# A change to a kernel

A Trainium2 kernel in Tile. Each change is traced through the code before it is run; then its result is given, and at the end why.

## The inputs

From the reference program:

~~~python
D_MODEL = 1024
BATCH = 1
SEQ = 256
DEPTH = 1
N_HEADS_ATT = 8
HEAD_DIM_ATT = 64
ATT_WIDTH = N_HEADS_ATT * HEAD_DIM_ATT
MOBA_BLOCK = 256
MOBA_TOPK = 3
MOBA_QCHUNK = 16
N_HEADS_RW = 8
HEAD_DIM_RW = 64
RW_WIDTH = N_HEADS_RW * HEAD_DIM_RW
DECAY_LORA = 64
ICLR_LORA = 64
VMIX_LORA = 32
RW_SHIFT_WIDTH = 3 * RW_WIDTH + DECAY_LORA + ICLR_LORA
IN_WIDTHS = (ATT_WIDTH, ATT_WIDTH, ATT_WIDTH, ATT_WIDTH, RW_SHIFT_WIDTH, RW_WIDTH, D_MODEL, D_MODEL)
D_IN = 4 * ATT_WIDTH + RW_SHIFT_WIDTH + RW_WIDTH + 2 * D_MODEL
RMS_EPS = 1e-6
GN_EPS = 64e-5
L2_EPS = 1e-12
NEG_INF = -1e30
kernel_name = "hybrid_moba_rwkv7_gated_block"
_drawn_inputs = setup_inputs
def setup_inputs(seed: int = 0) -> dict:
    key = jax.random.key(seed)
    ks = jax.random.split(key, 24)
    f32 = jnp.float32
    L, D, Lv = DEPTH, D_MODEL, DEPTH - 1
    def nrm(k, shape, scale):
        return jax.random.normal(k, shape, f32) * scale
    return {
        "x": nrm(ks[0], (BATCH, SEQ, D), 1.0),
        "norm_pre": 1.0 + nrm(ks[1], (L, D), 0.05),
        "norm_post": 1.0 + nrm(ks[2], (L, D), 0.05),
        "w_in": nrm(ks[3], (L, D, D_IN), D ** -0.5),
        "rw_mu": jax.random.uniform(ks[4], (L, RW_SHIFT_WIDTH), f32, 0.0, 1.0),
        "rw_w0": jax.random.uniform(ks[5], (L, RW_WIDTH), f32, -6.0, 0.5),
        "rw_w_up": nrm(ks[6], (L, DECAY_LORA, RW_WIDTH), 0.1 * DECAY_LORA ** -0.5),
        "rw_a0": nrm(ks[7], (L, RW_WIDTH), 0.5),
        "rw_a_up": nrm(ks[8], (L, ICLR_LORA, RW_WIDTH), 0.5 * ICLR_LORA ** -0.5),
        "rw_k_k": 0.85 + nrm(ks[9], (L, RW_WIDTH), 0.05),
        "rw_k_a": 1.0 + nrm(ks[10], (L, RW_WIDTH), 0.05),
        "rw_r_k": nrm(ks[11], (L, RW_WIDTH), 0.1),
        "rw_ln_g": 1.0 + nrm(ks[12], (L, RW_WIDTH), 0.05),
        "rw_ln_b": nrm(ks[13], (L, RW_WIDTH), 0.02),
        "rw_vmix_down": nrm(ks[14], (Lv, D, VMIX_LORA), D ** -0.5),
        "rw_vmix_mu": jax.random.uniform(ks[15], (Lv, VMIX_LORA), f32, 0.0, 1.0),
        "rw_vmix_up": nrm(ks[16], (Lv, VMIX_LORA, RW_WIDTH), 0.5 * VMIX_LORA ** -0.5),
        "rw_vmix0": nrm(ks[17], (Lv, RW_WIDTH), 0.5),
        "w_up_att": nrm(ks[18], (L, ATT_WIDTH, D), ATT_WIDTH ** -0.5),
        "w_up_rw": nrm(ks[19], (L, RW_WIDTH, D), RW_WIDTH ** -0.5),
        "w_out": nrm(ks[20], (L, D, D), D ** -0.5),
    }
def setup_inputs(seed=0):
    import zlib
    import numpy as np
    out = dict(_drawn_inputs(seed))
    spreads = {}
    factors = {'rw_w_up': 8.0, 'rw_ln_b': 4.428}
    for name, (base, spread) in spreads.items():
        noise = np.random.default_rng([zlib.crc32(name.encode()), seed]).standard_normal(out[name].shape)
        drawn = base * np.exp(spread * noise) if base else spread * noise
        out[name] = __import__('jax').numpy.asarray(drawn.astype(out[name].dtype))
    for name, factor in factors.items():
        out[name] = (out[name] * factor).astype(out[name].dtype)
    return out
~~~

## The kernel

This version passes the check below. Lines that stand in the diff are not repeated here, as marked.

~~~python
from contextlib import ExitStack
import concourse.bass as bass
import concourse.tile as tile
from concourse import mybir
from concourse.masks import make_identity
from concourse._compat import with_exitstack
F32 = mybir.dt.float32
F32R = mybir.dt.float32r
I32 = mybir.dt.int32
AF = mybir.ActivationFunctionType
ALU = mybir.AluOpType
PSUM = bass.MemoryType.PSUM
DRAM = bass.MemoryType.DRAM
P = 128
T = 256
D = 1024
KD = D // P
NP = 4
C = 64
NCH = T // C
DECAY_SCALE = 0.6065306597126334
RMS_EPS = 1e-6
GN_EPS = 64e-5
BIG = 1e33
DMA_SLOTS, SUB_STEPS = 3, 2
LOOKAHEAD = 3
PV_NPRE, PV_MU, PV_W0, PV_A0, PV_KK, PV_KA, PV_RK, PV_LNG, PV_LNB = 0, 8, 21, 25, 29, 33, 37, 41, 45
PV_N = 49
@with_exitstack
def block_kernel(ctx: ExitStack, tc: tile.TileContext, x, wp, pv, lora, npost, out, dbg=None):
    nc = tc.nc
    const = ctx.enter_context(tc.tile_pool(name="const", bufs=1))
    wraw_p = ctx.enter_context(tc.tile_pool(name="wraw", bufs=4))
    whi_p = ctx.enter_context(tc.tile_pool(name="whi", bufs=3))
    wlo_p = ctx.enter_context(tc.tile_pool(name="wlo", bufs=3))
    tmp = ctx.enter_context(tc.tile_pool(name="tmp", bufs=2))
    ps_mm = ctx.enter_context(tc.tile_pool(name="ps_mm", bufs=3, space=PSUM))
    ps_sm = ctx.enter_context(tc.tile_pool(name="ps_sm", bufs=5, space=PSUM))
    dram = ctx.enter_context(tc.tile_pool(name="dscratch", bufs=1, space=DRAM))
    def mmps():
        return ps_mm.tile([P, 512], F32, name="mmps")
    def smps():
        return ps_sm.tile([P, 512], F32, name="smps")
    def ct(shape, name, dt=F32):
        return const.tile(shape, dt, name=name)
    def tt(shape, name, dt=F32, bufs=None):
        return tmp.tile(shape, dt, name=name, **({} if bufs is None else {"bufs": bufs}))
    def tg():
# ... lines 49 to 63 stand in the diff
    make_identity(nc, ident)
    eps_rms = ct([P, 1], "eps_rms")
    nc.gpsimd.memset(eps_rms, RMS_EPS)
    eps_gn = ct([P, 1], "eps_gn")
    nc.gpsimd.memset(eps_gn, GN_EPS)
    onesb = ct([P, P], "onesb")
    nc.gpsimd.memset(onesb, 0.0)
    nc.gpsimd.memset(onesb[0:64, 0:64], 1.0)
    nc.gpsimd.memset(onesb[64:128, 64:128], 1.0)
    cent = ct([P, 64], "cent")
    for h in range(2):
        nc.gpsimd.tensor_scalar(out=cent[64 * h:64 * h + 64, :], in0=ident[64 * h:64 * h + 64, 64 * h:64 * h + 64],
                                scalar1=1.0, scalar2=-1.0 / 64, op0=ALU.mult, op1=ALU.add)
    msk = ct([P, P], "msk")
    nc.gpsimd.memset(msk, 1.0)
    for h in range(2):
        nc.gpsimd.affine_select(out=msk[64 * h:64 * h + 64, 0:64], in_=msk[64 * h:64 * h + 64, 0:64], pattern=[[1, 64]],
                                compare_op=ALU.is_gt, fill=0.0, base=0, channel_multiplier=-1)
        nc.gpsimd.affine_select(out=msk[64 * h:64 * h + 64, 64:128], in_=msk[64 * h:64 * h + 64, 64:128], pattern=[[1, 64]],
                                compare_op=ALU.is_ge, fill=0.0, base=0, channel_multiplier=-1)
    rst = ct([P, T], "rst")
    nc.gpsimd.memset(rst, 1.0)
    nc.gpsimd.memset(rst.rearrange("p (c t) -> p c t", c=NCH)[:, :, 0:1], 0.0)
    dist = ct([P, T], "dist")
    nc.gpsimd.iota(dist, pattern=[[-1, T]], base=P, channel_multiplier=1, allow_small_or_imprecise_dtypes=True)
    nc.gpsimd.affine_select(out=dist, in_=dist, pattern=[[-1, T]], compare_op=ALU.is_ge, fill=BIG, base=P, channel_multiplier=1)
    qsc = ct([P, NP], "qsc")
    for h in range(8):
        nc.gpsimd.memset(qsc[64 * (h % 2):64 * (h % 2) + 64, h // 2:h // 2 + 1], -0.125 * 2.0 ** (h + 1))
    omu = ct([P, 13], "omu")
    nc.vector.tensor_scalar(out=omu, in0=pvt[:, PV_MU:PV_MU + 13], scalar1=-1.0, scalar2=1.0, op0=ALU.mult, op1=ALU.add)
    oka = ct([P, 4], "oka")
# ... lines 96 to 110 stand in the diff
        nc.tensor.matmul(out=o, lhsT=lh, rhs=rh, start=first, stop=False)
        nc.tensor.matmul(out=o, lhsT=lh, rhs=rl, start=False, stop=False)
# ... lines 113 to 138 stand in the diff
        for k in range(KD):
            mm3(ps[:, 0:T], hi[:, k * P:(k + 1) * P], lo[:, k * P:(k + 1) * P], hh[:, k, :], hl[:, k, :], k == 0, k == KD - 1)
        return ps[:, 0:T]
    def shift(ps, m, dst):
        nc.scalar.activation(out=dst, in_=ps, func=AF.Identity, scale=omu[:, m:m + 1])
        nc.vector.scalar_tensor_tensor(out=dst[:, 1:T], in0=ps[:, 0:T - 1], scalar=pvc(PV_MU, m), in1=dst[:, 1:T],
# ... lines 145 to 162 stand in the diff
    nc.gpsimd.memset(X64[96:128, :, :, 0:32], 0.0)
    wda = ct([P, T], "wda")
    sgs, aas = [], []
    def c4(ap):
        return ap.rearrange("p (c t) -> p c t", c=NCH)
    def lora_phase():
        ps = proj_tile()
        shift(ps, 12, wda)
        nc.scalar.activation(out=wda[0:64, :], in_=wda[0:64, :], func=AF.Tanh)
        for p in range(NP):
            pl = smps()
            nc.tensor.matmul(out=pl[:, 0:T], lhsT=lor[0:64, p * P:(p + 1) * P], rhs=wda[0:64, :], start=True, stop=True)
            sg = tt([P, T], "sg", bufs=4)
            nc.scalar.activation(out=sg, in_=pl[:, 0:T], func=AF.Sigmoid, bias=pvc(PV_W0, p))
            pa = smps()
            nc.tensor.matmul(out=pa[:, 0:T], lhsT=lor[64:128, p * P:(p + 1) * P], rhs=wda[64:128, :], start=True, stop=True)
            aa = tt([P, T], "aa", bufs=4)
            nc.scalar.activation(out=aa, in_=pa[:, 0:T], func=AF.Sigmoid, bias=pvc(PV_A0, p))
            sgs.append(sg)
            aas.append(aa)
    ks, rs_, vs = [None] * NP, [None] * NP, [None] * NP
    def k_phase(p):
        ps = proj_tile()
        k = tt([P, T], "k")
        shift(ps, 4 + p, k)
        ks[p] = k
    def r_phase(p):
        ps = proj_tile()
        r = tt([P, T], "r")
        shift(ps, p, r)
        rs_[p] = r
    def v_phase(p):
        ps = proj_tile()
        v = tt([P, T], "v")
        shift(ps, 8 + p, v)
        vs[p] = v
    def pair_phase(p):
        cs = tg()
        nc.vector.tensor_tensor_scan(out=cs, data0=rst, data1=sgs[p], initial=0.0, op0=ALU.mult, op1=ALU.add)
        Gl = tt([P, NCH, C + 1], "Gl")
        nc.gpsimd.memset(Gl[:, :, 0:1], 1.0)
        nc.scalar.activation(out=Gl[:, :, 1:C + 1], in_=c4(cs), func=AF.Exp, scale=-DECAY_SCALE)
        nc.gpsimd.tensor_copy(out=Gc[:, p], in_=Gl[:, :, C:C + 1])
        gi = tg()
        nc.scalar.activation(out=gi, in_=cs, func=AF.Exp, scale=DECAY_SCALE)
        yield
        k2 = tg()
        nc.scalar.activation(out=k2, in_=ks[p], func=AF.Square, scale=pvc(PV_KK, p))
        pn = smps()
        nc.tensor.matmul(out=pn[:, 0:T], lhsT=onesb, rhs=k2, start=True, stop=True)
        rn = tg()
        nc.vector.tensor_scalar(out=rn, in0=pn[:, 0:T], scalar1=1e-24, scalar2=None, op0=ALU.max)
        nc.vector.reciprocal(out=rn, in_=rn)
        kap = tg()
        nc.scalar.activation(out=kap, in_=ks[p], func=AF.Identity, scale=pvc(PV_KK, p))
        km = tg()
# ... lines 219 to 235 stand in the diff
        pb = smps()
        nc.tensor.matmul(out=pb[:, 0:T], lhsT=onesb, rhs=rk, start=True, stop=True)
        nc.vector.tensor_tensor(out=bonv[:, p, :], in0=pb[:, 0:T], in1=vs[p], op=ALU.mult)
        yield
        pvv = smps().rearrange("p (c n) -> p c n", c=8)
        for c in range(NCH):
            nc.tensor.matmul(out=pvv[64:128, c, :], lhsT=vs[p][0:64, c * C:(c + 1) * C], rhs=cent[0:64, :], start=True, stop=True)
# ... lines 243 to 260 stand in the diff
            sl = slice(64 * h, 64 * h + 64)
            ps = p4(smps())
            for p in range(NP):
                nc.tensor.transpose(out=ps[:, p, :], in_=BK[sl, p, c, C * h:C * h + P], identity=ident[sl, sl])
            nc.scalar.copy(out=BKt[:, c, h], in_=ps)
    def inverse_phase():
        dn = dram.tile([64, 32, 32], F32, name="dn")
        dx = dram.tile([64, 32, 32], F32, name="dx")
        dt_ = dram.tile([64, 32, 32], F32, name="dt")
# ... lines 270 to 276 stand in the diff
        nc.gpsimd.memset(tb, 0.0)
        nc.gpsimd.memset(tb.rearrange("b s t -> b (s t)")[:, 0:1024:33], 1.0)
        for c in range(DMA_SLOTS):
            if c < NCH - 1:
                bkt_phase(c)
            yield
        for s in range(31):
            n = 31 - s
            pr = tg()[0:64, 0:n * (s + 1)].rearrange("b (t j) -> b t j", j=s + 1)
            nc.vector.tensor_tensor(out=pr, in0=fl[:, s, s + 1:32].unsqueeze(2).broadcast_to([64, n, s + 1]),
                                    in1=tb[:, s, 0:s + 1].unsqueeze(1).broadcast_to([64, n, s + 1]), op=ALU.mult)
            nc.vector.tensor_tensor(out=tb[:, s + 1:32, 0:s + 1], in0=tb[:, s + 1:32, 0:s + 1], in1=pr, op=ALU.add)
            if s % SUB_STEPS == SUB_STEPS - 1:
                yield
        xb = tt([P, 32, 32], "slot")[0:64]
        nc.scalar.copy(out=xb, in_=tb.rearrange("b t j -> b j t"))
        nc.scalar.dma_start(out=dx, in_=xb)
        nc.scalar.dma_start(out=dt_, in_=tb)
        for q in range(4):
            o = 32 * (q % 2)
            nc.scalar.dma_start(out=X64[32 * q:32 * q + 32, :, :, o:o + 32].rearrange("s p c t -> s (p c) t"),
                                in_=dx[16 * q:16 * q + 16].rearrange("b s t -> s b t"))
            if q % 2 == 0:
                nc.scalar.dma_start(out=X64[32 * q:32 * q + 32, :, :, 32:64].rearrange("s p c t -> s (p c) t"),
                                    in_=dt_[16 * q:16 * q + 16].rearrange("b s t -> s b t"))
        for _ in range(DMA_SLOTS):
            yield
        yps = smps().rearrange("p (q c n) -> p q c n", q=NP, c=NCH)
# ... lines 305 to 311 stand in the diff
        nc.vector.tensor_copy(out=ysb[96:128], in_=yps[96:128])
        yield
        xps = smps().rearrange("p (q c n) -> p q c n", q=NP, c=NCH)
        for p in range(NP):
            for c in range(NCH):
                for r0 in (0, 64):
                    nc.tensor.matmul(out=xps[r0:r0 + 32, p, c, :], lhsT=ysb[r0 + 32:r0 + 64, p, c, :],
                                     rhs=X64[r0 + 32:r0 + 64, p, c, 32:64], start=True, stop=True)
# ... lines 320 to 338 stand in the diff
        yield
# ... lines 340 to 366 stand in the diff
    yah = ct([P, NP, T], "yah", F32R)
    yal = ct([P, NP, T], "yal", F32R)
    def av_phase():
        pa = [mmps(), mmps()]
        for b in range(4):
            hi, lo = wblock()
            for i in range(2):
                for kk in range(2):
                    k = 2 * b + kk
                    ts = slice(i * P, (i + 1) * P)
                    wsl = slice(kk * 512, (kk + 1) * 512)
                    mm = [(hh, hi), (hl, hi), (hh, lo)]
                    for n, (a, w) in enumerate(mm):
                        nc.tensor.matmul(out=pa[i], lhsT=a[:, k, ts], rhs=w[:, wsl], start=(k == 0 and n == 0), stop=(k == KD - 1 and n == 2))
            if b < 3:
                yield
        for i in range(2):
            nc.scalar.copy(out=vtk[:, i, :], in_=pa[i])
        yield
    att_o = {}
    lgs, pts = {}, {}
    def att_scores(h):
        p, sl = h // 2, slice(64 * (h % 2), 64 * (h % 2) + 64)
        s = smps()
        nc.tensor.matmul(out=s[:, 0:P], lhsT=qT[sl, p, 0:P], rhs=kT[sl, p, 0:P], start=True, stop=True)
        nc.tensor.matmul(out=s[:, P:P + T], lhsT=qT[sl, p, P:T], rhs=kT[sl, p, :], start=True, stop=True)
        lg = tt([P, 384], "lg")
        mn = tt([P, 2], "mn", bufs=3)
        nc.vector.tensor_tensor_reduce(out=lg[:, 0:P], in0=s[:, 0:P], in1=dist[:, P:T], scale=1.0, scalar=3e38,
                                       op0=ALU.add, op1=ALU.min, accum_out=mn[:, 0:1])
        nc.vector.tensor_tensor_reduce(out=lg[:, P:P + T], in0=s[:, P:P + T], in1=dist, scale=1.0, scalar=3e38,
                                       op0=ALU.add, op1=ALU.min, accum_out=mn[:, 1:2])
        sl_ = 2.0 ** -(h + 1)
        nc.gpsimd.tensor_scalar(out=mn, in0=mn, scalar1=sl_, scalar2=None, op0=ALU.mult)
        l = tt([P, 2], "l", bufs=3)
        nc.scalar.activation(out=lg[:, 0:P], in_=lg[:, 0:P], func=AF.Exp, scale=-sl_, bias=mn[:, 0:1], accum_out=l[:, 0:1])
        nc.scalar.activation(out=lg[:, P:P + T], in_=lg[:, P:P + T], func=AF.Exp, scale=-sl_, bias=mn[:, 1:2], accum_out=l[:, 1:2])
        nc.vector.reciprocal(out=l, in_=l)
        nc.vector.tensor_scalar(out=lg[:, 0:P], in0=lg[:, 0:P], scalar1=l[:, 0:1], scalar2=None, op0=ALU.mult)
        nc.vector.tensor_scalar(out=lg[:, P:P + T], in0=lg[:, P:P + T], scalar1=l[:, 1:2], scalar2=None, op0=ALU.mult)
        lgs[h] = lg
    def att_transpose(h):
        tp = smps()
        for b in range(3):
            nc.tensor.transpose(out=tp[:, b * P:(b + 1) * P], in_=lgs[h][:, b * P:(b + 1) * P], identity=ident)
        pts[h] = tt([P, 384], "pt")
        nc.scalar.copy(out=pts[h], in_=tp[:, 0:384])
    def att_values(h):
        p, sl = h // 2, slice(64 * (h % 2), 64 * (h % 2) + 64)
        pt = pts[h]
        if h % 2 == 0:
            att_o[p] = smps()
        o = att_o[p]
        nc.tensor.matmul(out=o[sl, 0:T], lhsT=vtk[:, 0, h * 64:(h + 1) * 64], rhs=pt[:, 0:T], start=True, stop=False)
        nc.tensor.matmul(out=o[sl, P:T], lhsT=vtk[:, 1, h * 64:(h + 1) * 64], rhs=pt[:, T:384], start=False, stop=True)
        if h % 2 == 1:
            att_o[p] = tt([P, T], "sg", bufs=4)
            nc.scalar.copy(out=att_o[p], in_=o[:, 0:T])
    def att_phase():
        for h in range(10):
            if h < 8:
                att_scores(h)
            if 1 <= h < 9:
                att_transpose(h - 1)
            if h >= 2:
                att_values(h - 2)
            yield
    def silu(ps, sg):
        nc.scalar.activation(out=sg, in_=ps, func=AF.Sigmoid)
        nc.vector.tensor_tensor(out=sg, in0=ps, in1=sg, op=ALU.mult)
        return sg
# ... lines 438 to 455 stand in the diff
        nc.scalar.activation(out=dst, in_=proj_tile(), func=AF.Sigmoid)
    def up_pair(j0, yh, yl, done):
        hi, lo = wblock()
        for j in range(2):
            ps = mmps()[:, 0:T]
            for k in range(NP):
                ws = slice((j * NP + k) * P, (j * NP + k + 1) * P)
                mm3(ps, hi[:, ws], lo[:, ws], yh[:, k, :], yl[:, k, :], k == 0, k == NP - 1)
            done(j0 + j, ps)
    def ua(j):
        return uac[j // NP][:, j % NP, :]
    grw = []
    def up_att_done(j, ps):
        nc.vector.tensor_tensor(out=ua(j), in0=ps, in1=ua(j), op=ALU.mult)
    def up_rw_done(j, ps):
        g = grw[0][:, j, :]
        nc.vector.tensor_tensor(out=g, in0=ps, in1=g, op=ALU.mult)
        nc.vector.tensor_tensor(out=g, in0=g, in1=ua(j), op=ALU.add)
        split(g, us[0][:, j, :], us[1][:, j, :])
    class Lane:
        def __init__(self):
            self.gens = []
        def step(self):
            n = 0
            while self.gens:
                g, rate = self.gens[0]
                if n >= rate:
                    return
                try:
                    next(g)
                    n += 1
                except StopIteration:
                    self.gens.pop(0)
        def drain(self):
            while self.gens:
                self.step()
    rw, att = Lane(), Lane()
    def main():
        lora_phase()
        yield
        for p in range(NP):
            k_phase(p)
            yield
            r_phase(p)
            yield
# ... lines 501 to 507 stand in the diff
            nc.scalar.activation(out=qT[:, p, :], in_=ps, func=AF.Identity, scale=qsc[:, p:p + 1])
            yield
            ps = proj_tile()
            nc.scalar.copy(out=kT[:, p, :], in_=ps)
            if p == 0:
                att.gens.append((att_phase(), 1))
            yield
        for p in range(NP):
            at = att_o[p]
            nc.vector.tensor_tensor(out=at, in0=at, in1=silu(proj_tile(), tg()), op=ALU.mult)
# ... lines 518 to 526 stand in the diff
                gate(ua(j + n))
                yield
            up_pair(j, yah, yal, up_att_done)
            yield
        grw.append(ct([P, 3, NCH, T], "BK").rearrange("p a c t -> p (a c) t"))
        for j in range(KD):
# ... lines 533 to 541 stand in the diff
            yield
    for _ in main():
        for lane in (rw, att):
            lane.step()
    uh, ul = us
    res = [ct([P, D], "SVE"), ct([P, D], "SVO")]
    for i in range(2):
# ... lines 549 to 585 stand in the diff
    import numpy as np
    a = {k: np.asarray(v) for k, v in inputs.items()}
    w = a["w_in"][0].reshape(KD, P, -1)
    feat = lambda c0: w[:, :, c0:c0 + P].transpose(1, 0, 2).reshape(P, 1024)
    wide = lambda m, c0, b: m[2 * b:2 * b + 2, :, c0:c0 + 512].transpose(1, 0, 2).reshape(P, 1024)
    blocks = [feat(2048 + 1536)]
    for p in range(NP):
        for c0 in (2048 + 512, 2048, 2048 + 1024):
            blocks.append(feat(c0 + p * P))
    blocks += [wide(w, 1024, b) for b in range(4)]
    for p in range(NP):
        for c0 in (0, 512):
            blocks.append(feat(c0 + p * P))
    for c0 in (1536, 3712):
        for p in range(NP):
            blocks.append(feat(c0 + p * P))
    ups = []
    for n in ("w_up_att", "w_up_rw"):
        u = a[n][0].reshape(NP, P, KD, P)
        ups.append([u[:, :, j:j + 2].transpose(1, 2, 0, 3).reshape(P, 1024) for j in range(0, KD, 2)])
    for j in range(0, KD, 2):
        blocks += [feat(4224 + (j + n) * P) for n in range(2)]
        blocks.append(ups[0][j // 2])
    blocks += [feat(5248 + j * P) for j in range(KD)] + ups[1]
    wo = a["w_out"][0].reshape(KD, P, D)
    blocks += [wide(wo, n * 512, b) for n in range(2) for b in range(4)]
    wp = np.stack(blocks)
    cols = [a[n][0].reshape(-1, P) for n in ("norm_pre", "rw_mu", "rw_w0", "rw_a0", "rw_k_k", "rw_k_a", "rw_r_k", "rw_ln_g", "rw_ln_b")]
    pv = np.concatenate(cols, axis=0).T
    return {
        "x": a["x"][0],
        "wp": wp,
        "pv": np.ascontiguousarray(pv),
        "lora": np.concatenate([a["rw_w_up"][0], a["rw_a_up"][0]], axis=0),
        "npost": a["norm_post"][0],
    }
def kernel(**inputs):
    import concourse.bacc as _bacc
    from concourse.bass_utils import run_bass_kernel_spmd as _run
    nc = _bacc.Bacc("TRN2", target_bir_lowering=False, num_devices=1)
    arrays, args = {}, []
    for name, a in pack(inputs).items():
        arrays[f"in_{name}_dram"] = a
        args.append(nc.dram_tensor(f"in_{name}_dram", a.shape, mybir.dt.from_np(a.dtype), kind="ExternalInput").ap())
    out = nc.dram_tensor("out_0_dram", (T, D), F32, kind="ExternalOutput").ap()
    with tile.TileContext(nc) as tc:
        block_kernel(tc, *args, out)
    r = _run(nc, [arrays], core_ids=[0])
    return r.results[0]["out_0_dram"].reshape(1, T, D)
~~~

## The check

Each version is built for the chip and then run in the instruction-level simulator with its race detector on. The run must end, and the outputs must be finite and agree with the reference within bounds. A version can fail by a data race, a semaphore race, a deadlock, NaN or inf, wrong values, a read of memory that it has not written, or a refusal by the build. The simulator fills memory that was never written with NaN and refuses most reads of bytes that still belong to an earlier tile. Tile gives a tile its slot at its first write; tiles of one tag take their slots in the order in which the code first writes them, while other ready work may be reordered; a deadlock over slots is found when the kernel is built.

## Change 1, to the kernel above

~~~diff
--- before.py
+++ after.py
@@ -49,15 +49,13 @@
         return tmp.tile([P, T], F32, name="gen", bufs=12)
     def p4(ps):
         return ps[:, 0:NP * C].rearrange("p (q n) -> p q n", q=NP)
-    xt = []
+    nc.scalar.preload_act_table_set("sqrt_and_others")
+    xt = [tt([P, D], "slot") for _ in range(2)]
     for i in range(2):
-        t_ = tt([P, D], "slot")
-        (nc.sync if i == 0 else nc.scalar).dma_start(out=t_, in_=x[i * P:(i + 1) * P, :])
-        xt.append(t_)
+        nc.sync.dma_start(out=xt[i], in_=x[i * P:(i + 1) * P, :])
     pvt = ct([P, PV_N], "pvt")
     nc.scalar.dma_start(out=pvt, in_=pv)
     lor = ct([P, 512], "lor")
-    nc.scalar.dma_start(out=lor, in_=lora)
     def pvc(off, j):
         return pvt[:, off + j:off + j + 1]
     ident = ct([P, P], "ident")
@@ -96,15 +94,22 @@
     nc.vector.tensor_scalar(out=oka, in0=pvt[:, PV_KA:PV_KA + 4], scalar1=-1.0, scalar2=1.0, op0=ALU.mult, op1=ALU.add)
     ready = []
     issued = [0]
+    last_split = []
+    def split_tiles(b):
+        if b >= wp.shape[0] - 4:
+            return last_split.pop(0)
+        return whi_p.tile([P, 1024], F32R, name="whi"), wlo_p.tile([P, 1024], F32R, name="wlo")
     def wblock():
         while len(ready) < LOOKAHEAD and issued[0] < wp.shape[0]:
             raw = wraw_p.tile([P, 1024], F32, name="wraw")
             nc.sync.dma_start(out=raw, in_=wp[issued[0]])
             issued[0] += 1
-            hi = whi_p.tile([P, 1024], F32R, name="whi")
-            nc.scalar.copy(out=hi, in_=raw)
-            lo = wlo_p.tile([P, 1024], F32R, name="wlo")
-            nc.vector.tensor_tensor(out=lo, in0=raw, in1=hi, op=ALU.subtract)
+            hi, lo = split_tiles(issued[0] - 1)
+            n = 4 if issued[0] == 1 else 1
+            for q in range(n):
+                qs = slice(q * 1024 // n, (q + 1) * 1024 // n)
+                nc.scalar.copy(out=hi[:, qs], in_=raw[:, qs])
+                nc.vector.tensor_tensor(out=lo[:, qs], in0=raw[:, qs], in1=hi[:, qs], op=ALU.subtract)
             ready.append((hi, lo))
         return ready.pop(0)
     def mm3(o, lh, ll, rh, rl, first, last):
@@ -113,26 +118,28 @@
         nc.tensor.matmul(out=o, lhsT=ll, rhs=rh, start=False, stop=last)
     hh = ct([P, KD, T], "hh", F32R)
     hl = ct([P, KD, T], "hl", F32R)
-    ss = ct([P, 2], "ss")
+    ss = ct([P, 4], "ss")
     rs = ct([P, 2], "rs")
-    sq = ct([P, D], "ybh")
-    nc.scalar.activation(out=sq, in_=xt[0], func=AF.Square, accum_out=ss[:, 0:1])
-    sq2 = ct([P, D], "ybl")
-    nc.vector.scalar_tensor_tensor(out=sq2, in0=xt[1], scalar=1.0, in1=xt[1], op0=ALU.mult, op1=ALU.mult, accum_out=ss[:, 1:2])
-    xs = []
+    sq = tt([P, 2, 512], "pt")
     for i in range(2):
-        nc.scalar.activation(out=rs[:, i:i + 1], in_=ss[:, i:i + 1], func=AF.Sqrt, scale=1.0 / D, bias=eps_rms)
+        nc.scalar.activation(out=sq[:, 0, :], in_=xt[i][:, 0:512], func=AF.Square, accum_out=ss[:, 2 * i:2 * i + 1])
+        nc.vector.scalar_tensor_tensor(out=sq[:, 1, :], in0=xt[i][:, 512:D], scalar=1.0, in1=xt[i][:, 512:D], op0=ALU.mult, op1=ALU.mult,
+                                       accum_out=ss[:, 2 * i + 1:2 * i + 2])
+        nc.vector.tensor_tensor(out=rs[:, i:i + 1], in0=ss[:, 2 * i:2 * i + 1], in1=ss[:, 2 * i + 1:2 * i + 2], op=ALU.add)
+        nc.scalar.activation(out=rs[:, i:i + 1], in_=rs[:, i:i + 1], func=AF.Sqrt, scale=1.0 / D, bias=eps_rms)
         nc.vector.reciprocal(out=rs[:, i:i + 1], in_=rs[:, i:i + 1])
-        xsi = xt[i]
-        nc.vector.tensor_scalar(out=xsi, in0=xt[i], scalar1=rs[:, i:i + 1], scalar2=None, op0=ALU.mult)
-        xs.append(xsi)
-    for j in range(KD):
-        ps = smps()
-        for i in range(2):
-            nc.tensor.transpose(out=ps[:, i * P:(i + 1) * P], in_=xs[i][:, j * P:(j + 1) * P], identity=ident)
-        nc.scalar.activation(out=hh[:, j, :], in_=ps[:, 0:T], func=AF.Copy if False else AF.Identity, scale=pvc(PV_NPRE, j))
-        nc.vector.scalar_tensor_tensor(out=hl[:, j, :], in0=ps[:, 0:T], scalar=pvc(PV_NPRE, j), in1=hh[:, j, :],
-                                       op0=ALU.mult, op1=ALU.subtract)
+    for j in range(0, KD, 2):
+        cs_ = slice(j * P, (j + 2) * P)
+        nc.scalar.activation(out=xt[0][:, cs_], in_=xt[0][:, cs_], func=AF.Copy if False else AF.Identity, scale=rs[:, 0:1])
+        nc.vector.tensor_scalar(out=xt[1][:, cs_], in0=xt[1][:, cs_], scalar1=rs[:, 1:2], scalar2=None, op0=ALU.mult)
+        for jj in (j, j + 1):
+            ps = smps()
+            for i in range(2):
+                nc.tensor.transpose(out=ps[:, i * P:(i + 1) * P], in_=xt[i][:, jj * P:(jj + 1) * P], identity=ident)
+            nc.scalar.activation(out=hh[:, jj, :], in_=ps[:, 0:T], func=AF.Identity, scale=pvc(PV_NPRE, jj))
+            nc.vector.scalar_tensor_tensor(out=hl[:, jj, :], in0=ps[:, 0:T], scalar=pvc(PV_NPRE, jj), in1=hh[:, jj, :],
+                                           op0=ALU.mult, op1=ALU.subtract)
+    nc.scalar.dma_start(out=lor, in_=lora)
     def proj_tile():
         hi, lo = wblock()
         ps = mmps()
@@ -145,18 +152,18 @@
                                        op0=ALU.mult, op1=ALU.add)
     ARE = ct([P, NP, NCH, P], "ARE")
     ARO = ct([P, NP, NCH, P], "ARO")
-    BAR = ct([P, NP, NCH, P], "BAR")
+    SCE = ct([P, NP, NCH, P], "SCE")
+    SCO = ct([P, NP, NCH, P], "SCO")
     BK = ct([P, NP, NCH, 3 * C], "BK")
     BKt = ct([P, 3, 2, NP, C], "BKt")
     SVE = ct([P, NCH, NP, C], "SVE")
     SVO = ct([P, NCH, NP, C], "SVO")
-    UVE = ct([P, NCH, NP, C], "ybh")
-    UVO = ct([P, NCH, NP, C], "ybl")
+    UVE = ct([P, NCH, NP, C], "UVE")
+    UVO = ct([P, NCH, NP, C], "UVO")
     X64 = ct([P, NP, NCH, C], "X64")
     Gc = ct([P, NP, NCH, 1], "Gc")
     bonv = ct([P, NP, T], "bonv")
-    osb = ct([P, NP, T], "osb")
-    var = ct([P, NP, T], "var")
+    gz = ct([P, NP, T], "gz")
     nc.gpsimd.memset(SVE[0:64, 0], 0.0)
     nc.gpsimd.memset(SVO[64:128, 0], 0.0)
     nc.gpsimd.memset(X64[32:64, :, :, 0:32], 0.0)
@@ -219,17 +226,17 @@
         nc.scalar.activation(out=km, in_=aas[p], func=AF.Identity, scale=pvc(PV_KA, p), bias=oka[:, p:p + 1])
         nc.vector.tensor_tensor(out=km, in0=km, in1=ks[p], op=ALU.mult)
         yield
-        for h, dst in ((0, ARE), (1, ARO)):
-            sl = slice(64 * h, 64 * h + 64)
-            nc.vector.scalar_tensor_tensor(out=dst[sl, p, :, 0:C], in0=c4(kap)[sl], scalar=-1.0, in1=Gl[sl, :, 0:C],
-                                           op0=ALU.mult, op1=ALU.mult)
-            nc.vector.tensor_tensor(out=dst[sl, p, :, C:2 * C], in0=c4(rs_[p])[sl], in1=Gl[sl, :, 1:C + 1], op=ALU.mult)
+        ar = tt([P, NCH, P], "ar")
+        nc.vector.scalar_tensor_tensor(out=ar[:, :, 0:C], in0=c4(kap), scalar=-1.0, in1=Gl[:, :, 0:C], op0=ALU.mult, op1=ALU.mult)
+        nc.vector.tensor_tensor(out=ar[:, :, C:2 * C], in0=c4(rs_[p]), in1=Gl[:, :, 1:C + 1], op=ALU.mult)
+        nc.sync.dma_start(out=ARE[0:64, p], in_=ar[0:64])
+        nc.sync.dma_start(out=ARO[64:128, p], in_=ar[64:128])
         yield
         nc.vector.tensor_tensor(out=BK[:, p, :, C:2 * C], in0=c4(km), in1=c4(gi), op=ALU.mult)
         nc.vector.tensor_tensor(out=kap, in0=kap, in1=aas[p], op=ALU.mult)
         nc.vector.tensor_tensor(out=gi, in0=gi, in1=rn, op=ALU.mult)
         nc.vector.tensor_tensor(out=BK[:, p, :, 0:C], in0=c4(kap), in1=c4(gi), op=ALU.mult)
-        nc.gpsimd.tensor_copy(out=BK[64:128, p, :, 2 * C:3 * C], in_=BK[64:128, p, :, 0:C])
+        nc.sync.dma_start(out=BK[64:128, p, :, 2 * C:3 * C], in_=BK[64:128, p, :, 0:C])
         yield
         rk = tg()
         nc.vector.scalar_tensor_tensor(out=rk, in0=rs_[p], scalar=pvc(PV_RK, p), in1=km, op0=ALU.mult, op1=ALU.mult)
@@ -243,18 +250,16 @@
             nc.tensor.matmul(out=pvv[0:64, c, :], lhsT=vs[p][64:128, c * C:(c + 1) * C], rhs=cent[64:128, :], start=True, stop=True)
         for sl, a, b in ((slice(64, 128), SVE, UVE), (slice(0, 64), SVO, UVO)):
             nc.scalar.copy(out=a[sl, :, p, :], in_=pvv[sl, 0:NCH, :])
-            nc.gpsimd.tensor_copy(out=b[sl, :, p, :], in_=a[sl, :, p, :])
-        yield
-        for h, kd in ((0, ARE), (1, ARO)):
+            nc.sync.dma_start(out=b[sl, :, p, :], in_=a[sl, :, p, :])
+        yield
+        for h, kd, sct in ((0, ARE, SCE), (1, ARO, SCO)):
             bs = slice(64 * h, 64 * h + 64)
             kr = slice(64 - 64 * h, 128 - 64 * h)
             sc = smps().rearrange("p (c n) -> p c n", c=NCH)
             for c in range(NCH):
-                nc.tensor.matmul(out=sc[:, c, :], lhsT=BK[bs, p, c, C * h:C * h + P], rhs=kd[bs, p, c, :], start=True, stop=True)
-            nc.scalar.copy(out=BAR[bs, p, :, 0:C], in_=sc[bs, :, 0:C])
-            nc.vector.tensor_tensor(out=BAR[bs, p, :, C:P], in0=sc[bs, :, C:P],
-                                    in1=msk[bs, C:P].unsqueeze(1).broadcast_to([64, NCH, C]), op=ALU.mult)
-            nc.vector.tensor_tensor(out=kd[kr, p], in0=sc[kr], in1=msk[kr, :].unsqueeze(1).broadcast_to([64, NCH, P]), op=ALU.mult)
+                nc.tensor.matmul(out=sc[:, c, :], lhsT=BK[bs, p, c, C * h:C * h + P], rhs=ar[bs, c, :], start=True, stop=True)
+            nc.vector.tensor_tensor(out=sct[:, p], in0=sc, in1=msk.unsqueeze(1).broadcast_to([P, NCH, P]), op=ALU.mult)
+            nc.sync.dma_start(out=kd[kr, p], in_=sct[kr, p])
             yield
     def bkt_phase(c):
         for h in range(2):
@@ -270,7 +275,7 @@
         for q in range(4):
             o = 32 * (q % 2)
             nc.sync.dma_start(out=dn[16 * q:16 * q + 16].rearrange("b s t -> s b t"),
-                              in_=BAR[32 * q:32 * q + 32, :, :, o:o + 32].rearrange("s p c t -> s (p c) t"))
+                              in_=[SCE, SCO][q // 2][32 * q:32 * q + 32, :, :, o:o + 32].rearrange("s p c t -> s (p c) t"))
         fl = tt([P, 32, 32], "slot")[0:64]
         nc.sync.dma_start(out=fl, in_=dn)
         tb = tt([P, 32, 32], "slot")[0:64]
@@ -305,7 +310,7 @@
         for p in range(NP):
             for c in range(NCH):
                 for r0 in (0, 64):
-                    nc.tensor.matmul(out=yps[r0 + 32:r0 + 64, p, c, :], lhsT=BAR[r0:r0 + 32, p, c, 32:64], rhs=X64[r0:r0 + 32, p, c, 32:64],
+                    nc.tensor.matmul(out=yps[r0 + 32:r0 + 64, p, c, :], lhsT=[SCE, SCO][r0 // 64][r0:r0 + 32, p, c, 32:64], rhs=X64[r0:r0 + 32, p, c, 32:64],
                                      start=True, stop=True)
         ysb = tt([P, NP, NCH, 32], "ysb", bufs=1)
         nc.scalar.copy(out=ysb[32:64], in_=yps[32:64])
@@ -320,19 +325,19 @@
         nc.scalar.copy(out=X64[0:32, :, :, 32:64], in_=xps[0:32])
         nc.vector.tensor_copy(out=X64[64:96, :, :, 32:64], in_=xps[64:96])
         yield
-    EV = (slice(0, 64), ARE, SVE, UVE, slice(64, 128))
-    OD = (slice(64, 128), ARO, SVO, UVO, slice(0, 64))
+    EV = (slice(0, 64), ARE, SVE, UVE, SCE)
+    OD = (slice(64, 128), ARO, SVO, UVO, SCO)
     def chunk_phase(c):
         w = p4(smps())
         for p in range(NP):
-            for fs, AR, SV, UV, vr in (EV, OD):
+            for fs, AR, SV, UV, SC in (EV, OD):
                 nc.tensor.matmul(out=w[fs, p, :], lhsT=AR[:, p, c, 0:C], rhs=SV[:, c, p, :], start=True, stop=True)
         wsb = p4(tg())
         nc.scalar.copy(out=wsb, in_=w)
         yield
         u = p4(smps())
         for p in range(NP):
-            for fs, AR, SV, UV, vr in (EV, OD):
+            for fs, AR, SV, UV, SC in (EV, OD):
                 nc.tensor.matmul(out=u[fs, p, :], lhsT=X64[fs, p, c, :], rhs=wsb[fs, p, :], start=True, stop=True)
         nc.scalar.copy(out=UVE[0:64, c], in_=u[0:64])
         nc.vector.tensor_copy(out=UVO[64:128, c], in_=u[64:128])
@@ -340,27 +345,39 @@
         if c < NCH - 1:
             s = p4(smps())
             for p in range(NP):
-                for h, (fs, AR, SV, UV, vr) in enumerate((EV, OD)):
+                for h, (fs, AR, SV, UV, SC) in enumerate((EV, OD)):
                     nc.tensor.matmul(out=s[fs, p, :], lhsT=BKt[:, c, h, p, :], rhs=UV[:, c, p, :], start=True, stop=True)
-            for fs, AR, SV, UV, vr in (EV, OD):
+            for fs, AR, SV, UV, SC in (EV, OD):
                 gc = Gc[fs, :, c, :].broadcast_to([64, NP, C])
                 dst = SV[fs, c + 1]
                 nc.vector.tensor_tensor(out=dst, in0=s[fs], in1=SV[fs, c], op=ALU.add)
                 nc.vector.tensor_tensor(out=dst, in0=dst, in1=gc, op=ALU.mult)
         o = p4(smps())
         for p in range(NP):
-            for fs, AR, SV, UV, vr in (EV, OD):
+            for fs, AR, SV, UV, SC in (EV, OD):
                 nc.tensor.matmul(out=o[fs, p, :], lhsT=SV[:, c, p, :], rhs=AR[:, p, c, C:2 * C], start=True, stop=False)
-                nc.tensor.matmul(out=o[fs, p, :], lhsT=UV[fs, c, p, :], rhs=BAR[fs, p, c, C:2 * C], start=False, stop=True)
+                nc.tensor.matmul(out=o[fs, p, :], lhsT=UV[fs, c, p, :], rhs=SC[fs, p, c, C:2 * C], start=False, stop=True)
+        osb, o2 = p4(tg()), p4(tg())
+        nc.scalar.activation(out=o2, in_=o, func=AF.Square)
+        nc.scalar.copy(out=osb, in_=o)
+        tails.append((c, osb, o2))
+        yield
+    tails = []
+    def norm_chunk(c, osb, o2):
         ts = slice(c * C, (c + 1) * C)
-        nc.vector.tensor_copy(out=osb[:, :, ts], in_=o)
-        yield
-        o2 = p4(tg())
-        nc.scalar.activation(out=o2, in_=osb[:, :, ts], func=AF.Square)
         vps = p4(smps())
         nc.tensor.matmul(out=vps, lhsT=onesb, rhs=o2, start=True, stop=True)
-        nc.scalar.copy(out=var[:, :, ts], in_=vps)
-        yield
+        rv = o2
+        nc.scalar.activation(out=rv, in_=vps, func=AF.Sqrt, scale=1.0 / 64, bias=eps_gn)
+        nc.vector.reciprocal(out=rv, in_=rv)
+        nc.vector.tensor_tensor(out=osb, in0=osb, in1=rv, op=ALU.mult)
+        nc.vector.tensor_tensor(out=osb, in0=osb, in1=gz[:, :, ts], op=ALU.mult)
+        nc.vector.tensor_tensor(out=osb, in0=osb, in1=bonv[:, :, ts], op=ALU.add)
+        split(osb, yb[0][:, :, ts], yb[1][:, :, ts])
+    def norm_phase():
+        while tails:
+            norm_chunk(*tails.pop(0))
+            yield
     qT = ct([P, NP, T], "qT")
     kT = ct([P, NP, T], "kT")
     vtk = ct([P, 2, 512], "vtk")
@@ -438,18 +455,6 @@
     def split(src, hi, lo):
         nc.scalar.copy(out=hi, in_=src)
         nc.vector.tensor_tensor(out=lo, in0=src, in1=hi, op=ALU.subtract)
-    zrw = []
-    def norm_phase():
-        nc.scalar.activation(out=var, in_=var, func=AF.Sqrt, scale=1.0 / 64, bias=eps_gn)
-        for p in range(NP):
-            o = osb[:, p, :]
-            nc.vector.reciprocal(out=var[:, p, :], in_=var[:, p, :])
-            nc.vector.tensor_tensor(out=o, in0=o, in1=var[:, p, :], op=ALU.mult)
-            nc.scalar.activation(out=o, in_=o, func=AF.Identity, scale=pvc(PV_LNG, p), bias=pvc(PV_LNB, p))
-            nc.vector.tensor_tensor(out=o, in0=o, in1=bonv[:, p, :], op=ALU.add)
-            nc.vector.tensor_tensor(out=o, in0=o, in1=zrw[p], op=ALU.mult)
-            split(o, yb[0][:, p, :], yb[1][:, p, :])
-        yield
     uac = []
     yb, us = [], []
     def gate(dst):
@@ -501,7 +506,7 @@
             v_phase(p)
             rw.gens.append((pair_phase(p), 2))
             yield
-        rw.gens += [(inverse_phase(), 1)] + [(chunk_phase(c), 1) for c in range(NCH)]
+        rw.gens += [(inverse_phase(), 1)] + [(chunk_phase(c), 1) for c in range(NCH)] + [(norm_phase(), 1)]
         yield from av_phase()
         for p in range(NP):
             ps = proj_tile()
@@ -518,9 +523,12 @@
             split(at, yah[:, p, :], yal[:, p, :])
             yield
         for p in range(NP):
-            zrw.append(silu(proj_tile(), tt([P, T], "aa", bufs=4)))
+            z = silu(proj_tile(), tg())
+            nc.scalar.activation(out=gz[:, p, :], in_=z, func=AF.Identity, scale=pvc(PV_LNG, p))
+            nc.vector.scalar_tensor_tensor(out=bonv[:, p, :], in0=bonv[:, p, :], scalar=pvc(PV_LNB, p), in1=z, op0=ALU.add, op1=ALU.mult)
             yield
         att.drain()
+        yb.extend([ct([P, NP, T], "ybh", F32R), ct([P, NP, T], "ybl", F32R)])
         uac.extend([ct([P, NP, T], "qT"), ct([P, NP, T], "kT")])
         for j in range(0, KD, 2):
             for n in range(2):
@@ -533,9 +541,6 @@
             gate(grw[0][:, j, :])
             yield
         rw.drain()
-        yb.extend([ct([P, NP, T], "ybh", F32R), ct([P, NP, T], "ybl", F32R)])
-        for _ in norm_phase():
-            pass
         us.extend([ct([P, KD, T], "ARE", F32R), ct([P, KD, T], "ARO", F32R)])
         for j in range(0, KD, 2):
             up_pair(j, yb[0], yb[1], up_rw_done)
@@ -549,37 +554,49 @@
         nc.sync.dma_start(out=res[i], in_=x[i * P:(i + 1) * P, :])
     npo = ct([P, D], "X64")
     nc.gpsimd.dma_start(out=npo, in_=npost.partition_broadcast(P))
-    yall = ct([P, 2, D], "BAR")
-    ysb_ = [[None, None], [None, None]]
-    sso = ct([P, 4], "sso")
-    for n in range(2):
-        py = [mmps(), mmps()]
-        for b in range(4):
-            hi, lo = wblock()
-            for i in range(2):
-                ts = slice(i * P, (i + 1) * P)
-                for kk in range(2):
-                    k = 2 * b + kk
-                    wsl = slice(kk * 512, (kk + 1) * 512)
-                    for m, (a, w) in enumerate([(uh, hi), (ul, hi), (uh, lo)]):
-                        nc.tensor.matmul(out=py[i], lhsT=a[:, k, ts], rhs=w[:, wsl], start=(k == 0 and m == 0), stop=(k == KD - 1 and m == 2))
-        for i in range(2):
-            y = yall[:, i, n * 512:(n + 1) * 512]
-            nc.vector.tensor_copy(out=y, in_=py[i])
-            junk = tt([P, D], "slot")[:, 0:512]
-            nc.scalar.activation(out=junk, in_=y, func=AF.Square, accum_out=sso[:, 2 * i + n:2 * i + n + 1])
-            ysb_[i][n] = y
-    for i in range(2):
+    yall = ct([P, 2, D], "SCE")
+    lt = [ct([P, 2, D], n, F32R) for n in ("hh", "hl", "SCO")] + [ct([P, 1, D], n, F32R) for n in ("qT", "kT")]
+    last_split.extend([(lt[0][:, 0], lt[2][:, 0]), (lt[0][:, 1], lt[2][:, 1]), (lt[1][:, 0], lt[3][:, 0]), (lt[1][:, 1], lt[4][:, 0])])
+    sso = ct([P, 2, 3], "sso")
+    def out_mm(ps, b, hi, lo, i, c0, n):
+        ts = slice(i * P, (i + 1) * P)
+        for kk in range(2):
+            k = 2 * b + kk
+            wsl = slice(kk * 512 + c0, kk * 512 + c0 + n)
+            for m, (a, w) in enumerate([(uh, hi), (ul, hi), (uh, lo)]):
+                nc.tensor.matmul(out=ps, lhsT=a[:, k, ts], rhs=w[:, wsl], start=(k == 0 and m == 0), stop=(k == KD - 1 and m == 2))
+    def collect(ps, i, c0, n, s):
+        junk = tt([P, D], "slot")[:, 0:n]
+        nc.scalar.activation(out=junk, in_=ps, func=AF.Square, accum_out=sso[:, i, s:s + 1])
+        nc.vector.tensor_tensor(out=yall[:, i, c0:c0 + n], in0=ps, in1=npo[:, c0:c0 + n], op=ALU.mult)
+    def finish(i, parts):
         r = tt([P, 1], "rfin")
-        nc.vector.tensor_tensor(out=r, in0=sso[:, 2 * i:2 * i + 1], in1=sso[:, 2 * i + 1:2 * i + 2], op=ALU.add)
+        nc.vector.tensor_reduce(out=r, in_=sso[:, i, 0:parts], op=ALU.add, axis=mybir.AxisListType.X)
         nc.scalar.activation(out=r, in_=r, func=AF.Sqrt, scale=1.0 / D, bias=eps_rms)
         nc.vector.reciprocal(out=r, in_=r)
         for n in range(2):
-            y = ysb_[i][n]
             cs_ = slice(n * 512, (n + 1) * 512)
-            nc.vector.scalar_tensor_tensor(out=y, in0=y, scalar=r, in1=npo[:, cs_], op0=ALU.mult, op1=ALU.mult)
-            nc.vector.tensor_tensor(out=y, in0=y, in1=res[i][:, cs_], op=ALU.add)
-            nc.sync.dma_start(out=out[i * P:(i + 1) * P, cs_], in_=y)
+            nc.vector.scalar_tensor_tensor(out=yall[:, i, cs_], in0=yall[:, i, cs_], scalar=r, in1=res[i][:, cs_], op0=ALU.mult, op1=ALU.add)
+            (nc.sync if n == 0 else nc.scalar).dma_start(out=out[i * P:(i + 1) * P, cs_], in_=yall[:, i, cs_])
+    py = [mmps(), mmps()]
+    for b in range(4):
+        hi, lo = wblock()
+        for i in range(2):
+            out_mm(py[i], b, hi, lo, i, 0, 512)
+    for i in range(2):
+        collect(py[i], i, 0, 512, 0)
+    blocks = [wblock() for _ in range(4)]
+    ps = mmps()
+    for b in range(4):
+        out_mm(ps, b, *blocks[b], 0, 0, 512)
+    collect(ps, 0, 512, 512, 1)
+    finish(0, 2)
+    for q in range(2):
+        ps = mmps()[:, 0:T]
+        for b in range(4):
+            out_mm(ps, b, *blocks[b], 1, q * T, T)
+        collect(ps, 1, 512 + q * T, T, 1 + q)
+    finish(1, 3)
     if dbg is not None:
         dbg(nc, locals())
 def pack(inputs):
~~~

### Trace

1. Hunks in order.
- Set-up: `preload_act_table_set`; both x tiles load on sync; the `lor` load moves later.
- `wblock`: new `split_tiles`; block 0 is split in quarters; the last 4 blocks take tiles from `last_split`.
- Pre-norm: `ss` is [P,4]; `sq` moves to tag "pt" at [P,2,512]; xt is scaled in place by column pairs.
- Buffers: BAR, osb, var go; SCE, SCO, gz come; UVE and UVO get their own tags.
- Pair phase: new `ar` tile, DMA copies into ARE, ARO, BK, UVE, UVO; scores go to SCE/SCO.
- Inverse and chunk: BAR reads become SCE/SCO; osb and o2 are "gen" tiles kept in `tails`.
- Norm: per chunk, in the rw lane; gz and bonv are prepared in main.
- Output: `lt` reuses hh, hl, SCO, qT, kT; the last half is split into N=512 and 2 x N=256.

2. Is `lor` read before its load? `lora_phase` runs inside main(), after the moved DMA. It is written first. `nc.scalar.preload_act_table_set` is a builder call no printed line defines; its existence is left open. Later Exp and Sigmoid uses get their own table loads.

3. Pre-norm. For i=0, ss columns 0 and 1 are written; for i=1, columns 2 and 3; each pair is added into rs[:, i] before Sqrt. sq halves are output only. j runs 0,2,4,6, with cs_ from j*128 to (j+2)*128, and the transposes of jj=j, j+1 read exactly those columns. Correct.

4. Does `last_split.pop(0)` run on an empty list? wp holds 13+4+8+8+12+8+4+8 = 65 blocks, so b >= 61 pops. After call m, issued is m+2. Main consumes 57 calls, so issued is 59, highest index 58. Output call 3 issues index 61, after `last_split.extend`. Safe. Four pops, four entries.

5. `lt` sizes: hh, hl and SCO have 2048 elements, qT and kT 1024; they match. hh's last readers are the gates in main; uac in qT/kT is last read in `up_rw_done`; SCO in the last chunk. All precede the new first writes, so no slot cycle arises.

6. Scores. For h=0, lhsT is BK[0:64, 0:128], so rows 0:64 are the b part and 64:128 the k part. `sct[:, p]` is masked on all rows. The old BAR left columns 0:C unmasked. Does that alter the inverse? `fl[:, s, s + 1:32]` reads only s<t, kept by the is_gt mask, and the yps block (rows 0:32, columns 32:64) has s<t everywhere. Same values. For h=1, BK columns 64:192 give k rows then b rows; kr is 0:64. It needs the DMA into 2C:3C, which precedes it in code on the same tile, so Tile waits on its semaphore. ARE rows 0:64 come from ar and 64:128 from SCE; ARO mirrors this. All bytes are written.

7. Is norm_phase run before yb or gz exists? Main steps: lora 1, k/r/v 2 to 13, av 14 to 17, q/k 18 to 25, attention gates 26 to 29, z 30 to 33; yb is extended there. In rw, each pair has 8 yields at rate 2, from step 4 to 19; inverse has 3+15+3+1+1 = 23 yields, steps 20 to 42; four chunks at 3 yields take 43 to 54. norm starts after that, in the drain. gz, bonv and yb all exist. bonv of p=3 is written at step 18, before main rewrites it at 33.

8. Do the held "gen" tiles block? From chunk 0's o2 on, the requests are 8 held tiles plus 3 later wsb, 11 against `bufs=12`; norm_chunk asks for none (`rv = o2`), and gates ask for none. No cycle even with rotating slots.

9. Norm algebra: old (o*r*g + b + bonv)*z; new o*r*(g*z) + (bonv+b)*z. Equal.

10. Output: i=0 sums sso 0,1; i=1 sums 0,1,2, with columns 512 to 767 and 768 to 1023. yall holds y*npo, then times r plus res. Equal. The accumulation groups each have their own PSUM tile, start on k=0 and m=0. Sound.

11. Space: growth is large. New: SCE+SCO 16384 bytes, own UVE+UVO 8192 (the ybh/ybl tags stay, for yb), gz 4096, ar 2 x 2048, and "pt" from 1536 to 4096 in each of 2 slots, +5120: 37888. Gone: BAR 8192, osb 4096, var 4096: 16384. Net +21504 bytes per partition. Does it fit? All tags are visible, so the sum can be formed.

12. const pool, 32-byte padded: small constants through oka 6304; hh, hl 16384; ss, rs 64; ARE, ARO, SCE, SCO 32768; BK 12288; BKt 6144; SVE, SVO, UVE, UVO, X64 20480; Gc 64; bonv, gz 8192; wda 1024; qT, kT 8192; vtk 4096; yah, yal 8192; ybh, ybl 8192; sso 32. Total 132416.
Weight pools: wraw 4 x 4096, whi and wlo 3 x 4096 each: 40960. Running 173376.
tmp: slot 8192, gen 12288, sg 4096, aa 4096, k, r, v 6144, Gl 2112, ar 4096, pt 8192, lg 3072, mn and l 192, ysb 2048, rfin 64: 54592. Total 227968 bytes, 222.6 KiB.

13. Against what limit? The Trainium skill's SBUF page gives 224 KiB active per partition on trn2, less a 16 KiB DMA-descriptor scratch, about 208 KiB usable: 212992 bytes. The total exceeds it by 14976 bytes. The version before stood at 206464 and fits below it. Can tags overlap to save it? Each tag in a pool keeps its own slots, the pools are all entered on one ExitStack and stay open for the whole kernel, and the removed tags have been subtracted. Only if the scratch were not reserved would 227968 fit under 229376.

14. Weighing. Dataflow, slots and numbers all close. The one fault is space, met when the pools are allocated, before anything runs. The remaining doubt is whether the builder actually withholds the 16 KiB, with 1408 bytes to spare if it does not. The forecast is a refusal by the build for want of SBUF.

Verdict before the run: the build refuses it (chance of passing: 32 in 100).

### Result

The version was refused by the build.

~~~text
ValueError: Not enough space for pool "tmp" with 53.3125 kb per partition, max_allocated=0 in MemoryType.SB. There was 38.53125 kb per partition left
  Pool allocated at kernel.py:36
  line 649, in kernel: block_kernel(tc, *args, out)
~~~

## Trying a fix

Steps 12 and 13 found this fault. The 53.3125 kb for pool "tmp" is exactly step 12's 54592 bytes; 38.53125 kb left is 39456. The shortfall is 15136 bytes, 160 above step 13's 14976, so a repair must free at least that much.

~~~diff
--- before.py
+++ after.py
@@ -121,5 +121,5 @@
     ss = ct([P, 4], "ss")
     rs = ct([P, 2], "rs")
-    sq = tt([P, 2, 512], "pt")
+    sq = ct([P, 2, 512], "gz")
     for i in range(2):
         nc.scalar.activation(out=sq[:, 0, :], in_=xt[i][:, 0:512], func=AF.Square, accum_out=ss[:, 2 * i:2 * i + 1])
@@ -159,6 +159,6 @@
     SVE = ct([P, NCH, NP, C], "SVE")
     SVO = ct([P, NCH, NP, C], "SVO")
-    UVE = ct([P, NCH, NP, C], "UVE")
-    UVO = ct([P, NCH, NP, C], "UVO")
+    UVE = ct([P, NCH, NP, C], "ybh")
+    UVO = ct([P, NCH, NP, C], "ybl")
     X64 = ct([P, NP, NCH, C], "X64")
     Gc = ct([P, NP, NCH, 1], "Gc")
@@ -227,5 +227,5 @@
         nc.vector.tensor_tensor(out=km, in0=km, in1=ks[p], op=ALU.mult)
         yield
-        ar = tt([P, NCH, P], "ar")
+        ar = tt([P, NCH, P], "ar", bufs=1)
         nc.vector.scalar_tensor_tensor(out=ar[:, :, 0:C], in0=c4(kap), scalar=-1.0, in1=Gl[:, :, 0:C], op0=ALU.mult, op1=ALU.mult)
         nc.vector.tensor_tensor(out=ar[:, :, C:2 * C], in0=c4(rs_[p]), in1=Gl[:, :, 1:C + 1], op=ALU.mult)
~~~

Sharing "ybh" and "ybl" frees 8192 bytes, moving `sq` to "gz" frees 5120, and one "ar" slot frees 2048: 15360 in all, leaving 224 bytes spare. Each new owner first writes after the old owner's last use in code, including the norm after chunk 3, so no slot cycle should arise. The margin is thin but exact. What remains is a second fault hidden by the refusal, such as a race in the new DMA copies. Chance of passing: 83 in 100.

The patched version passed the check.

The run confirms that the three edits bring the pools within the space, and the patched version then passed the check, though not run on a chip. Together they cure the shortage; with 224 bytes spare, each is needed by the sum. Given up are the second "ar" slot, so that each pair's first write of `ar` waits for the last use of the previous pair's, and the own tags of UVE and UVO. `sq` could also have gone back to "ybh".

## Why change 1 failed

The rule that decides is Tile's: within a pool each tag keeps `bufs` slots, each as large as the largest tile of that tag, and all the pools here stay open together. The message gives what the earlier pools leave. Before the change, UVE and UVO shared their slots with sq, sq2 and yb under "ybh" and "ybl", "pt" held only [P, 384] tiles, and BAR was one buffer.

On a chip. The build refuses this version, so no program exists and nothing reaches a chip.

The trace in hindsight. The forecast of a refusal was right, and its cause too. Steps 11 to 13 decided it, and step 12's sum for "tmp" equals the message's figure exactly.

Step 13's 14976 bytes is the right difference from the 212992 it assumes, but the shortfall by the message is 15136. Step 12's 173376 plus the 39456 left makes 212832, 160 below the limit used, 212992; what holds those 160 is not shown.

Step 14's doubt, whether the 16 KiB are withheld, is settled: with 229376 bytes available, the 227968 counted would have fit. The refused build did not reach the dataflow steps. The patched version ran them, with its own slots for `sq`, UVE, UVO and `ar`, and passed; it also shows that the builder knows `preload_act_table_set`, which step 2 left open.

To carry over. When a change splits a shared buffer, gives an aliased tile its own tag or puts a larger tile under a multi-slot tag, add up every pool as `bufs` times the largest tile of each tag. On trn2, compare that with about 208 KiB, not 224.
